# A change to a kernel

A Trainium2 kernel in raw Bass. Each change is traced through the code before it is run; then its result is given, and at the end why.

## The inputs

From the reference program:

~~~python
D_MODEL = 1024
BATCH = 1
SEQ = 512
DEPTH = 2
HEAD_DIM = 64
ATTN_Q_HEADS = D_MODEL // (2 * HEAD_DIM)
ATTN_KV_HEADS = max(1, ATTN_Q_HEADS // 4)
RET_HEADS = D_MODEL // (2 * HEAD_DIM)
ATTN_WIDTH = ATTN_Q_HEADS * HEAD_DIM
KV_WIDTH = ATTN_KV_HEADS * HEAD_DIM
RET_WIDTH = RET_HEADS * HEAD_DIM
MIX_WIDTH = ATTN_WIDTH + RET_WIDTH
IN_SPLITS = (ATTN_WIDTH,
             ATTN_WIDTH + KV_WIDTH,
             ATTN_WIDTH + 2 * KV_WIDTH,
             ATTN_WIDTH + 2 * KV_WIDTH + RET_WIDTH,
             ATTN_WIDTH + 2 * KV_WIDTH + 2 * RET_WIDTH,
             ATTN_WIDTH + 2 * KV_WIDTH + 3 * RET_WIDTH)
IN_WIDTH = ATTN_WIDTH + 2 * KV_WIDTH + 4 * RET_WIDTH
WINDOW = 128
ATTN_BLOCK = 128
RET_CHUNK = 128
ROPE_THETA = 10000.0
RET_THETA = 10000.0
D_FF = ((8 * D_MODEL // 3 + 127) // 128) * 128
LN_EPS = 1e-5
GN_EPS = 1e-6
DEEPNORM_ALPHA = (2 * DEPTH) ** 0.25
DEEPNORM_BETA = (8 * DEPTH) ** -0.25
DEPTH_2 = 1
N_META = 16
A_HEADS = 4
A_DK = 64
def setup_inputs(seed=0):
    out = dict(first_inputs(seed))
    for name, value in second_inputs(seed + 1).items():
        if name != "x":
            out[name + "_2"] = value
    return out
def setup_inputs(seed=0):
    import zlib
    import numpy as np
    out = dict(_drawn_inputs(seed))
    spreads = {}
    factors = {'attn_sinks': 8.0,
     'ffn1_norm_2': 4.47,
     'a_q_norm_2': 5.986,
     'a_k_norm_2': 6.563,
     'a_subln_2': 7.926,
     'b_kv_norm_2': 8.0,
     'b_q_norm_2': 8.0,
     'ffn2_norm_2': 8.0}
    for name, (base, spread) in spreads.items():
        noise = np.random.default_rng([zlib.crc32(name.encode()), seed]).standard_normal(out[name].shape)
        drawn = base * np.exp(spread * noise) if base else spread * noise
        out[name] = __import__('jax').numpy.asarray(drawn.astype(out[name].dtype))
    for name, factor in factors.items():
        out[name] = (out[name] * factor).astype(out[name].dtype)
    return out
~~~

## The kernel

This version passes the check below. Parts that the changes do not touch are left out, as marked.

~~~python
from contextlib import ExitStack
import numpy as np
import concourse.bass as bass
from concourse import mybir
F32 = mybir.dt.float32
F32R = mybir.dt.float32r
ALU = mybir.AluOpType
ACT = mybir.ActivationFunctionType
AX = mybir.AxisListType
P = 128
BIG = 1.0e30
SEQ = 512
META = 16
LEN = META + SEQ
TOK = slice(META, LEN)
# ... lines 16 to 19 left out
KT = D // P
# ... lines 21 to 30 left out
IN_TILES_1 = 22
# ... lines 32 to 44 left out
GROUP = 3
# ... lines 46 to 49 left out
        self.sem, self.by, self.keys, self.told = sem, by, list(keys), 0
        self.value = {k: base + by * (i + 1) for i, k in enumerate(self.keys)}
    def at(self, key):
        return self.sem, self.value[key]
    def inc(self, key):
        assert self.keys[self.told] == key, (self.keys[self.told], key)
        self.told += 1
        return self.sem, self.by
# ... lines 58 to 60 left out
    def inc(self):
        self.count += 1
        return self.sem, 1
# ... lines 64 to 68 left out
    def wait_ge(self, sem, value):
        if self.seen.get(id(sem), 0) < value:
            self.seen[id(sem)] = value
            self.eng.wait_ge(sem, value)
# ... lines 73 to 78 left out
        at = min(range(count + 1 - n), key=lambda a: (max(age[a:a + n]), a))
# ... lines 80 to 118 left out
def build(nc, t):
    ctx = ExitStack()
    with ctx:
        sb = lambda name, shape, dt=F32: ctx.enter_context(nc.sbuf_tensor(name, shape, dt))
        pe, act, dve = Queue(nc.tensor), Queue(nc.scalar), Queue(nc.vector)
        pool, sp = Queue(nc.gpsimd), Queue(nc.sync)
        sems = {}
        def signal(name, keys, by=1):
            keys = list(keys)
            if name not in sems:
                sems[name] = [ctx.enter_context(nc.semaphore(name)), 0]
            sem, base = sems[name]
            sems[name][1] += by * len(keys)
            return Signal(sem, base, keys, by)
# ... lines 133 to 142 left out
        z_sum = sb("z_sum", [P, LEN])
        neg_mean = sb("neg_mean", [P, LEN])
# ... lines 145 to 153 left out
        psum = ctx.enter_context(nc.psum_tensor("psum", [P, 8, 512], F32))
# ... lines 155 to 167 left out
        w_used = signal("w_used", everything)
# ... lines 169 to 213 left out
        def pe_wait_banks(held):
            for sem, value in held:
                pe.wait_ge(sem, value)
# ... lines 217 to 234 left out
        def outs_of(bank, wide, cut=None, part=None):
# ... lines 236 to 241 left out
        def x_operand(entry, part):
            last = entry.parts[-1] if part is None else part
# ... lines 244 to 246 left out
        def pe_group(u0, wide, banks, entry, tiles=GROUP):
# ... lines 248 to 257 left out
        def ffn(tag, u0, wide, entry, leave, group=GROUP, prepare=None):
# ... lines 259 to 374 left out
        class Norm:
            def __init__(self, tag, wide, u_next, ends=True, splits=True):
# ... lines 377 to 383 left out
                if ends:
                    last = [(KT - 1, 0), (KT - 1, 1)]
# ... lines 386 to 449 left out
        class LayerNorm(Norm):
# ... lines 451 to 492 left out
            def dve_part(self, part):
# ... lines 494 to 499 left out
                nc.vector.reciprocal(z_sum[:, c], z_sum[:, c]).then_inc(*self.inverse.inc(part))
            def dve_centre(self, k, part):
                c, n = self.cols[part], self.n(part)
                dve.wait_ge(*self.inverse.at(part))
                nc.vector.scalar_tensor_tensor(
                    x[:, k, c], psum[:, 6 + part, 0:n], -1.0 / D, x[:, k, c],
                    ALU.mult, ALU.add).then_inc(*self.centred.inc((k, part)))
            def dve_scale(self, k, part):
                c = self.cols[part]
                dve.wait_ge(*self.centred.at((k, part)))
                nc.vector.scalar_tensor_tensor(
                    x[:, k, c], x[:, k, c], gain(self.g, k), z_sum[:, c],
                    ALU.mult, ALU.mult).then_inc(*self.scaled.inc((k, part)))
            def dve_lowered(self, k, part):
                self.dve_low(k, part, x[:, k, self.cols[part]], self.moved.at((k, part)))
            def dve_z_last(self, part):
                c = self.cols[part]
                dve.wait_ge(*self.last_done(part))
                nc.vector.tensor_tensor(x[:, KT - 1, c], x[:, KT - 1, c],
                                        self.last_product(part),
                                        ALU.add).then_inc(*self.z.inc((KT - 1, part)))
# ... lines 521 to 550 left out
        class FfnNorm(LayerNorm):
# ... lines 552 to 556 left out
            def pe_after(self, m, p):
                if (m, p) == (EARLY, 0):
                    pe_wait_banks(left[4])
# ... lines 560 to 562 left out
            def pe_last(self, part, at):
                if (part, at) == (0, 1):
                    pe.wait_ge(*self.z.at(EARLY))
                    for p in (0, 1):
                        pe_wait_banks(left[6 + p])
# ... lines 568 to 584 left out
            def dve_before(self, m, bank):
                k = m - 1
                dve.wait_ge(*w_used.at(self.u_down + 3 * k + 2))
                product = psum[:, bank(self.n_up + k), :]
                if k < EARLY:
                    dve.wait_ge(*self.x_before(k))
                    nc.vector.scalar_tensor_tensor(
                        x[:, k, TOK], x[:, k, TOK], self.scale, product,
                        ALU.mult, ALU.add).then_inc(*self.z.inc(k))
                else:
                    dve.wait_ge(*self.shifted.at(k))
                    nc.vector.tensor_tensor(x[:, k, TOK], x[:, k, TOK], product,
                                            ALU.add).then_inc(*self.z.inc(k))
            def dve_after(self, m, p):
                if (m, p) == (EARLY, 1):
                    dve.wait_ge(*self.negated.at(0))
                    for k in range(EARLY, KT):
                        dve.wait_ge(*self.x_before(k))
                        nc.vector.scalar_tensor_tensor(
                            x[:, k, TOK], x[:, k, TOK], self.scale, neg_mean[:, TOK],
                            ALU.mult, ALU.add).then_inc(*self.shifted.inc(k))
                    dve.wait_ge(*self.total.at(EARLY - 1))
                    for k in range(EARLY):
                        dve.wait_ge(*self.z.at(k))
                        nc.vector.tensor_tensor(
                            x[:, k, TOK], x[:, k, TOK], neg_mean[:, TOK],
                            ALU.add).then_inc(*self.shifted.inc(k))
            def pool_sums(self):
                for k in range(1, EARLY):
# ... lines 614 to 616 left out
                    nc.gpsimd.tensor_tensor(
                        z_sum[:, TOK], (x[:, 0] if k == 1 else z_sum)[:, TOK], x[:, k, TOK],
                        ALU.add).then_inc(*self.total.inc(k))
        class RmsNorm(Norm):
            def __init__(self, tag, wide, g, u_next, x_done=None, scale=1.0, ends=True):
                Norm.__init__(self, tag, wide, u_next, ends)
                self.g, self.x_before, self.scale = g, x_done, scale
                self.y = [hid[0], hid[1], neg_mean, square[0]]
# ... lines 625 to 632 left out
            def pe_sums(self):
                pe.wait_ge(*self.sq_total.at(KT - 2))
                for p in (0, 1):
                    pe_wait_banks(left[6 + p])
# ... lines 637 to 648 left out
            def dve_z(self, m, product, done):
# ... lines 650 to 652 left out
                nc.vector.scalar_tensor_tensor(view, product, self.scale, view, ALU.mult,
                                               ALU.add).then_inc(*self.z.inc(m))
            def dve_before(self, m, bank):
                self.dve_z(m - 1, self.product(bank(self.n_up + m - 1)),
                           w_used.at(self.u_down + 3 * m - 1))
            def dve_after(self, m, p):
                pass
            def dve_z_last(self, part):
# ... lines 661 to 663 left out
                nc.vector.scalar_tensor_tensor(
                    x[:, KT - 1, c], self.last_product(part), self.scale, x[:, KT - 1, c],
                    ALU.mult, ALU.add).then_inc(*self.z.inc((KT - 1, part)))
            def act_root(self, part):
                act.wait_ge(*self.summed.at(part))
                nc.scalar.activation(
                    z_sum[:, self.cols[part]], psum[:, 6 + part, 0:self.n(part)], ACT.Sqrt,
                    bias=eps[:, 1:2], scale=1.0 / D).then_inc(*self.root.inc(part))
            def act_out(self, k, part):
                c = self.cols[part]
                act.wait_ge(*self.scaled.at((k, part)))
                nc.scalar.copy(x_hi[:, k, c], self.y[k % 4][:, c]).then_inc(
# ... lines 676 to 689 left out
            def dve_inverse(self, part):
                c = self.cols[part]
                dve.wait_ge(*self.root.at(part))
                nc.vector.reciprocal(z_sum[:, c], z_sum[:, c]).then_inc(*self.inverse.inc(part))
            def dve_scale(self, k, part):
                c = self.cols[part]
                dve.wait_ge(*self.inverse.at(part))
                nc.vector.scalar_tensor_tensor(
                    self.y[k % 4][:, c], x[:, k, c], gain(self.g, k), z_sum[:, c],
                    ALU.mult, ALU.mult).then_inc(*self.scaled.inc((k, part)))
# ... lines 700 to 726 left out
        class BlockNorm(FfnNorm):
# ... lines 728 to 736 left out
            def act_out(self, k, part):
                c, full = self.cols[part], self.spread(part)
                act.wait_ge(*self.scaled.at((k, part)))
# ... lines 740 to 792 left out
            def finish_pool(self):
# ... lines 794 to 796 left out
                for part in (0, 1):
                    full = self.spread(part)
                    for k in range(1, KT):
# ... lines 800 to 802 left out
                        nc.gpsimd.tensor_tensor(
                            sq_sum[:, full], sq_sum[:, full], square[k % 2][:, full],
                            ALU.add).then_inc(*self.total2.inc((k, part)))
# ... lines 806 to 815 left out
        class Output(RmsNorm):
            def __init__(self, x_done):
                RmsNorm.__init__(self, "out", False, None, None, x_done, 0.5)
                self.stored = signal("stored", range(KT + 1), by=16)
# ... lines 820 to 823 left out
            def finish(self):
                self.dve_z_last(0)
                self.dve_z_last(1)
                for m in range(KT - 1):
                    sp.wait_ge(*self.z.at(m))
                    nc.sync.dma_start(t["out"][m * P:(m + 1) * P, :], x[:, m, TOK]).then_inc(
                        *self.stored.inc(m))
                for part in (0, 1):
                    m, c = KT - 1, self.cols[part]
                    sp.wait_ge(*self.z.at((m, part)))
                    nc.sync.dma_start(t["out"][m * P:(m + 1) * P, c.start - META:c.stop - META],
                                      x[:, m, c]).then_inc(*self.stored.inc(m + part))
                sp.wait_ge(*self.stored.at(KT))
        class MixNorm(LayerNorm):
            def __init__(self, tag, g, b, u_next, u_out, x_done):
# ... lines 839 to 841 left out
                self.z_first = signal("z_first", range(KT))
# ... lines 843 to 845 left out
            def dve_first(self, m, product):
                dve.wait_ge(*w_used.at(self.u_out + m))
                dve.wait_ge(*self.x_before(m))
                nc.vector.scalar_tensor_tensor(
                    x[:, m, TOK], x[:, m, TOK], self.scale, product,
                    ALU.mult, ALU.add).then_inc(*self.z_first.inc(m))
            def pool_total(self, m):
                pool.wait_ge(*self.z_first.at(m))
                if m > 1:
                    pool.wait_ge(*self.total.at(m - 1))
                nc.gpsimd.tensor_tensor(
                    z_sum[:, TOK], (x[:, 0] if m == 1 else z_sum)[:, TOK], x[:, m, TOK],
                    ALU.add).then_inc(*self.total.inc(m))
            def act_negate(self, product):
                act.wait_ge(*self.mean_summed.at(0))
                nc.scalar.mul(neg_mean[:, TOK], product,
                              -1.0 / (EARLY * P)).then_inc(*self.negated.inc(0))
            def dve_shift(self, m):
                dve.wait_ge(*self.negated.at(0))
                dve.wait_ge(*self.z_first.at(m))
                if m < EARLY:
                    dve.wait_ge(*self.total.at(EARLY - 1))
                nc.vector.tensor_tensor(x[:, m, TOK], x[:, m, TOK], neg_mean[:, TOK],
                                        ALU.add).then_inc(*self.shifted.inc(m))
            def dve_second(self, m, product):
                dve.wait_ge(*w_used.at(self.u_out + KT + m))
                dve.wait_ge(*self.shifted.at(m))
                nc.vector.tensor_tensor(x[:, m, TOK], x[:, m, TOK], product,
                                        ALU.add).then_inc(*self.z.inc(m))
                if m:
# ... lines 876 to 878 left out
                    nc.vector.tensor_tensor(
                        hid[0][:, TOK], (x[:, 0] if m == 1 else hid[0])[:, TOK], x[:, m, TOK],
                        ALU.add).then_inc(*self.left_sum.inc(m))
            def pe_sums(self):
                pe.wait_ge(*self.left_sum.at(KT - 2))
                for p in (0, 1):
                    pe_wait_banks(left[6 + p])
# ... lines 886 to 894 left out
        def mixer_1(layer, entry, leave):
            u0 = stage_first[f"mix_{layer}"]
            u_out = u0 + IN_TILES_1
# ... lines 898 to 913 left out
            prob = [tensor(f"prob{i}", [P, 4, 2 * P]) for i in range(3)]
            prob_t = [tensor(f"prob_t{i}", [P, 4 * P]) for i in range(2)]
            state = tensor("state", [P, NB - 1, HD])
            v_raw = tensor("v_raw", [P, SEQ])
# ... lines 918 to 924 stand in the diff
            value_tiles = [1] + [8 + 3 * j for j in range(4)]
            gate_tiles = [18 + j for j in range(4)]
            items = [(jp, n) for jp in range(2) for n in range(NB)]
            item_start = [5.35, 6.4, 7.5, 8.9, 10.8, 13.0, 15.2, 17.3]
            ended = lambda tile: GROUP + 0.04 * tile if tile < GROUP else tile + 1.0
            def timetable():
                order = []
                for tile in range(IN_TILES_1):
                    order.append((tile if tile < 1 else max(tile, GROUP + tile * 0.005) + 0.02,
                                  "split", u0 + tile + AHEAD))
                    if tile >= GROUP:
# ... lines 936 to 944 stand in the diff
                              (e + 0.35, "v_made", v)]
                for i, s in enumerate(item_start):
                    order += [(s, "score", i), (s + 0.1, "mask", i), (s + 0.45, "exp", i),
                              (s + 0.95, "denom", i), (s + 1.0, "prob", i),
# ... lines 949 to 951 left out
                for j in range(4):
                    e = 9.0 + 3 * j
                    g = ended(gate_tiles[j])
# ... lines 955 to 965 left out
                for m in range(KT):
                    order += [(22 + m / 2, "first", m),
                              (22 + m / 2 + 0.02, "split", u_out + m + AHEAD),
                              (22.55 + m / 2, "z_first", m)]
# ... lines 970 to 980 left out
            uses = []
            for step, item in order:
                if step == "turn":
                    uses += [((step, (item, kb)), 1) for kb in range(blocks(item))]
# ... lines 985 to 993 stand in the diff
            v_raw_made = signal("v_raw_made", keys("v_raw"))
            v_turned = signal("v_turned", keys("v_turn"))
            v_made = signal("v_made", keys("v_made"))
            scored = signal("scored", keys("score"))
# ... lines 998 to 1026 left out
            gate_made = signal("gate_made", keys("gate"))
# ... lines 1028 to 1030 left out
            rope_loaded = [signal(f"rope_loaded{i}", [0], by=16) for i in range(2)]
            tab_loaded = signal("tab_loaded", [0], by=16)
# ... lines 1033 to 1037 left out
            def pe_wait_side(step, item):
                at, before = banks[step, item]
                for bank, held in before:
                    if held is None:
                        pe_wait_banks(left[bank])
                    else:
                        pe.wait_ge(*bank_readers[held[0]](held[1]))
# ... lines 1045 to 1051 stand in the diff
                    return gate_made.at(gate_tiles.index(tile))
                tile -= IN_TILES_1
                return leave.z_first.at(tile) if tile < KT else leave.z.at(tile - KT)
            def rotary(r):
                if r == 0:
                    return k_a[:], [], rope[:, 0, :], rope[:, 1, :]
                if r < 5:
                    return q_a[:, r - 1, :], [], rope[:, 0, :], rope[:, 1, :]
                j, is_k = divmod(r - 5, 2)
                read = [r_scored.at(j - 2)] if j >= 2 else []
# ... lines 1062 to 1069 left out
            def mixer_pe():
                for i in range(GROUP):
                    pe_wait_banks(left[i])
                pe_group(u0, False, range(GROUP), entry)
                for step, item in order:
                    if step == "product":
                        tile, q = item
                        if q == 0:
                            pe.wait_ge(*tile_reader(tile - GROUP))
                        done = pe_piece(u0 + tile, outs_of(tile % GROUP, False),
                                        x_operand(entry, None), True, True,
                                        [2 * q, 2 * q + 1])
                        if q == 3:
                            done.then_inc(*w_used.inc(u0 + tile))
                    elif step == "v_turn":
                        b = pe_wait_side(step, item)
                        pe.wait_ge(*v_raw_made.at(item))
# ... lines 1087 to 1091 left out
                    elif step == "score":
# ... lines 1093 to 1096 left out
                        pe.wait_ge(*turned.at(1 + 2 * jp + 1))
# ... lines 1098 to 1129 left out
                    elif step == "k_turn":
                        b = pe_wait_side(step, item)
                        pe.wait_ge(*turned.at(6 + 2 * item))
# ... lines 1133 to 1137 left out
                    elif step == "r_score":
                        b = pe_wait_side(step, item)
                        pe.wait_ge(*turned.at(6 + 2 * item))
# ... lines 1141 to 1186 left out
                    elif step == "r_stat":
                        b = pe_wait_side(step, item)
                        pe.wait_ge(*o_squared.at(item))
                        nc.tensor.matmul(psum[:, b, :], half[:], o_sq[:], start=True,
                                         stop=True).then_inc(*o_stat.inc(item))
                    elif step == "first":
                        tile = IN_TILES_1 + item
                        pe.wait_ge(*tile_reader(tile - GROUP))
                        pe_piece(u_out + item, outs_of(tile % GROUP, False), y_operand,
                                 True, True).then_inc(*w_used.inc(u_out + item))
                    elif step == "mean":
                        b = pe_wait_side(step, item)
                        pe.wait_ge(*leave.total.at(EARLY - 1))
                        nc.tensor.matmul(psum[:, b, :], ones[:], z_sum[:, TOK], start=True,
                                         stop=True).then_inc(*leave.mean_summed.inc(0))
            def mixer_act():
# ... lines 1203 to 1216 stand in the diff
                        if item:
                            act.wait_ge(*v_turned.at(item - 1))
                        nc.scalar.copy(v_raw[:], psum[:, tile % GROUP, :]).then_inc(
                            *v_raw_made.inc(item))
                    elif step == "v_made":
# ... lines 1222 to 1227 left out
                        nc.scalar.copy(out[:].rearrange("p n f -> p (n f)"),
# ... lines 1229 to 1240 left out
                    elif step == "p_made":
                        for kb in range(blocks(item)):
# ... lines 1243 to 1245 left out
                            nc.scalar.copy(prob_t[kb][:],
                                           psum[:, banks["turn", (item, kb)][0], :]).then_inc(
                                               *p_made.inc((item, kb)))
                    elif step == "y_high":
                        jp, n = items[item]
                        act.wait_ge(*valued.at(item))
                        nc.scalar.copy(
# ... lines 1253 to 1255 left out
                    elif step == "o_made":
# ... lines 1257 to 1259 left out
                        nc.scalar.copy(o[item % 2], psum[:, banks["r_out", item][0], :]).then_inc(
# ... lines 1261 to 1272 left out
                    elif step == "gate":
                        tile = gate_tiles[item]
                        act.wait_ge(*w_used.at(u0 + tile))
# ... lines 1276 to 1284 stand in the diff
                        act.wait_ge(*r_gated.at(item))
                        act.wait_ge(*w_used.at(u0 + IN_TILES_1 - 1))
                        nc.scalar.copy(x_hi[:, 4 + item, TOK], y_r[:, item, :]).then_inc(
                            *r_high.inc(item))
                    elif step == "negate":
                        leave.act_negate(psum[:, banks["mean", 0][0], :])
            def mixer_dve():
                dve.wait_ge(*tab_loaded.at(0))
                for step, item in order:
                    if step == "split":
# ... lines 1295 to 1311 stand in the diff
                        width = blocks(item) * P
                        st, s = small[item % 2], prob[item % 2][:, :, 0:width]
                        b = banks["score", item][0]
                        dve.wait_ge(*scored.at(item))
                        if item >= 2:
                            dve.wait_ge(*p_turned.at((item - 2, blocks(item - 2) - 1)))
                        nc.vector.scalar_tensor_tensor(
                            s, psum[:, b:b + 2, :].rearrange(
                                "p b (j k) -> p (b j) k", j=2)[:, :, 0:width], HD ** -0.5,
                            table("band")[:, 2 * P - width:].unsqueeze(1).to_broadcast(
                                [P, 4, width]), ALU.mult, ALU.add).then_inc(*masked.inc(item))
# ... lines 1323 to 1331 left out
                        nc.vector.tensor_scalar(st[:, 0:4], st[:, 0:4], -1.0, None,
                                                ALU.mult).then_inc(*topped.inc((item, 2)))
                        dve.wait_ge(*topped.at((item, 2)))
                        nc.vector.tensor_tensor(pair(st[:, 4:8]), sink, pair(st[:, 0:4]),
                                                ALU.add).then_inc(*topped.inc((item, 3)))
                    elif step == "denom":
                        st = small[item % 2]
                        dve.wait_ge(*exped.at(item))
                        nc.vector.tensor_tensor(st[:, 8:12], st[:, 8:12], st[:, 4:8],
                                                ALU.add).then_inc(*summed.inc(item))
# ... lines 1342 to 1353 left out
                    elif step == "k_made":
# ... lines 1355 to 1357 left out
                        nc.vector.tensor_tensor(
# ... lines 1359 to 1361 left out
                            table("w_k")[:, item * P:(item + 1) * P].unsqueeze(1).to_broadcast(
                                [P, NB, P]), ALU.mult).then_inc(*k_made.inc(item))
                    elif step == "decay":
# ... lines 1365 to 1368 left out
                        nc.vector.tensor_tensor(
# ... lines 1370 to 1372 left out
                            table("decay")[:, 2 * item * P:2 * (item + 1) * P].rearrange(
                                "p (s i) -> p s i", s=2).unsqueeze(2).to_broadcast(
                                    [P, 2, NB, P]), ALU.mult).then_inc(*decayed.inc(item))
                    elif step == "state":
# ... lines 1377 to 1382 left out
                        for n in range(1, NB - 1):
                            dve.wait_ge(*stated.at((item, n - 1)))
                            nc.vector.scalar_tensor_tensor(
# ... lines 1386 to 1388 left out
                                ALU.mult, ALU.add).then_inc(*stated.inc((item, n)))
                    elif step == "o_centred":
                        dve.wait_ge(*o_summed.at(item))
                        nc.vector.scalar_tensor_tensor(
                            o[item % 2], psum[:, banks["r_sum", item][0], :], -1.0 / HD,
                            o[item % 2], ALU.mult, ALU.add).then_inc(*o_centred.inc(item))
# ... lines 1395 to 1397 left out
                    elif step == "r_low":
                        dve.wait_ge(*r_high.at(item))
                        nc.vector.tensor_tensor(
                            x_lo[:, 4 + item, TOK], y_r[:, item, :],
                            x_hi[:, 4 + item, TOK].bitcast(F32),
                            ALU.subtract).then_inc(*r_low.inc(item))
                    elif step == "z_first":
                        leave.dve_first(item, psum[:, (IN_TILES_1 + item) % GROUP, :])
                    elif step == "shift":
                        leave.dve_shift(item)
            def mixer_pool():
                pool.wait_ge(*w_used.at(u0 - 1))
# ... lines 1410 to 1412 left out
                nc.gpsimd.dma_start(rope[:, 2:4, :], t["rope"][:, 2:4, :]).then_inc(
                    *rope_loaded[1].inc(0))
                for step, item in order:
                    if step == "split":
# ... lines 1417 to 1425 stand in the diff
                        s = prob[item % 2][:, :, 0:width]
                        pool.wait_ge(*denom.at(item))
                        nc.gpsimd.tensor_tensor(
                            s, s, small[item % 2][:, 8:12].unsqueeze(2).to_broadcast(
                                [P, 4, width]), ALU.mult).then_inc(*prob_made.inc(item))
                    elif step == "weighted":
                        pool.wait_ge(*turned.at(5 + 2 * item))
# ... lines 1433 to 1435 left out
                        nc.gpsimd.tensor_tensor(
                            q_w[item % 2][:].rearrange("p (n c) -> p n c", n=NB),
                            q_r[item % 2][:].rearrange("p (n c) -> p n c", n=NB),
                            table("w_q")[:, item * P:(item + 1) * P].unsqueeze(1).to_broadcast(
                                [P, NB, P]), ALU.mult).then_inc(*weighted.inc(item))
                    elif step == "o_norm":
                        pool.wait_ge(*o_inverse.at(item))
                        nc.gpsimd.tensor_tensor(y_r[:, item, :], o[item % 2], o_sq[:],
                                                ALU.mult).then_inc(*o_normed.inc(item))
                    elif step == "r_gated":
                        pool.wait_ge(*gate_made.at(item))
                        pool.wait_ge(*o_normed.at(item))
                        nc.gpsimd.tensor_tensor(y_r[:, item, :], y_r[:, item, :], raw[item % 2],
                                                ALU.mult).then_inc(*r_gated.inc(item))
# ... lines 1450 to 1468 stand in the diff
            def out_pe():
                for m in range(KT - 1):
                    pe.wait_ge(*tile_reader(IN_TILES_1 + KT + m - GROUP))
                    pe_piece(u_second + m, outs_of(bank(m), False), y_operand, True,
                             True).then_inc(*w_used.inc(u_second + m))
                u = u_second + KT - 1
                pe.wait_ge(*tile_reader(IN_TILES_1 + 2 * KT - 1 - GROUP))
                pe_piece(u, outs_of(leave.last_bank[0], False, MID, 0), y_operand, True,
                         True).then_inc(*leave.half_down.inc(0))
                leave.pe_sums()
                pe_wait_banks(left[leave.last_bank[1]])
                outs = outs_of(leave.last_bank[1], False, MID, 1)
                pe_piece(u, outs, y_operand, True, False, [0, 1])
                leave.pe_late(0)
                pe_piece(u, outs, y_operand, False, True, [2, 3]).then_inc(*w_used.inc(u))
# ... lines 1484 to 1506 left out
            for m in range(KT - GROUP, KT):
# ... lines 1508 to 1511 left out
        hot_loaded = signal("hot_loaded", [0], by=16)
        bias_loaded = signal("bias_loaded", [0], by=16)
        cut_loaded = signal("cut_loaded", [0], by=16)
        looked = signal("looked", [0])
        bias_rows = signal("bias_rows", range(3))
        rows_stored = signal("rows_stored", [0], by=16)
# ... lines 1518 to 1520 left out
        class Prepare:
            def __init__(self):
                self.hot, self.rows = square[0][0:BUCKETS, 0:REL_N], square[1][0:8, 0:REL_N]
                self.table = z_sum[0:BUCKETS, REL_N:REL_N + 8]
                self.cut = z_sum[0:8, 0:REL_N]
# ... lines 1526 to 1548 left out
            def dve(self, step):
                if step == 0:
                    g0 = gain_at["lambda_q1"]
                    nc.vector.tensor_tensor(
                        lam[0:HD, 2:4], gains[0:HD, g0:g0 + 3:2], gains[0:HD, g0 + 1:g0 + 4:2],
                        ALU.mult).then_inc(*lam_steps.inc(0))
# ... lines 1555 to 1563 left out
                    nc.vector.tensor_tensor(self.rows, self.rows, self.cut, ALU.add).then_inc(
# ... lines 1565 to 1572 left out
        class Mix2Norm(RmsNorm):
            def __init__(self, tag, g, u_next, u_out, x_done):
                RmsNorm.__init__(self, tag, False, g, u_next)
                self.u_out, self.u_last, self.first_before = u_out, u_out + 2 * KT - 1, x_done
                self.z_first = signal("z_first", range(KT))
                self.x_before = self.z_first.at
            def dve_first(self, m, product):
                dve.wait_ge(*w_used.at(self.u_out + m))
                dve.wait_ge(*self.first_before(m))
                nc.vector.tensor_tensor(x[:, m, TOK], x[:, m, TOK], product, ALU.add).then_inc(
                    *self.z_first.inc(m))
        def mixer_2(entry, leave):
# ... lines 1585 to 1629 left out
            tmp = [hid[0], hid[1], neg_mean]
            a_s = [(square[0], square[1]), (z_sum, sq_sum)]
# ... lines 1632 to 1641 left out
            ended = lambda tile: GROUP + 0.04 * tile if tile < GROUP else tile + 1.0
# ... lines 1643 to 1651 left out
            def timetable():
                order = []
                for tile in range(IN_TILES_2):
                    order.append((tile if tile < 1 else max(tile, GROUP + tile * 0.005) + 0.02,
                                  "split", u0 + tile + AHEAD))
                    if tile >= GROUP:
# ... lines 1658 to 1719 left out
                for m in range(KT):
                    order += [(24.2 + m / 2, "first", m),
                              (24.22 + m / 2, "split", u_out + m + AHEAD),
                              (24.75 + m / 2, "z_first", m)]
# ... lines 1724 to 1795 left out
            def tile_reader(tile):
                if tile in kind:
                    what, i = kind[tile]
                    return made({"q_i": "q_i", "k_i": "k_i", "w_i": "w_raw", "q": "q_square",
                                 "k": "k_square", "v": "v_raw", "c": "c_square",
                                 "qb": "qb_raw"}[what], i)
                tile -= IN_TILES_2
                return leave.z_first.at(tile) if tile < KT else leave.z.at(tile - KT)
# ... lines 1804 to 1810 left out
            def pe_wait_side(step, item):
                at, before = banks[step, item]
                for b, held in before:
                    if held is None:
                        pe_wait_banks(left[b])
# ... lines 1816 to 1818 left out
            def pe_wait_tile(tile):
                at, before = tile_bank[tile]
                for b, held in before:
                    if held is None:
                        pe_wait_banks(left[b])
                    else:
                        pe.wait_ge(*tile_reader(held))
# ... lines 1826 to 1860 left out
            def mixer_pe():
# ... lines 1862 to 1864 left out
                for step, item in order:
                    if step == "product":
# ... lines 1867 to 1869 left out
                        last = pe_piece(u0 + tile, outs_of(tile_bank[tile][0], wide(tile)),
                                        x_operand(entry, None), True, True, [2 * q, 2 * q + 1])
                        if q == 3:
                            last.then_inc(*w_used.inc(u0 + tile))
                    elif step == "w_turn":
                        b = pe_wait_side(step, item)
                        pe.wait_ge(*made("w_raw", 0))
                        raw = buffer("w", 0)
                        for n in range(NB):
                            last = nc.tensor.transpose(
# ... lines 1880 to 1882 left out
                        last.then_inc(*tell(step, item))
# ... lines 1884 to 1892 left out
                    elif step == "q_stat":
                        b = pe_wait_side(step, item)
                        pe.wait_ge(*made("q_square", item))
                        for n in range(NB):
                            last = nc.tensor.matmul(
# ... lines 1898 to 1901 left out
                    elif step in ("k_stat", "c_stat"):
# ... lines 1903 to 1906 left out
                        for i in range(2):
                            last = nc.tensor.matmul(
# ... lines 1909 to 1915 left out
                    elif step == "v_b":
# ... lines 1917 to 1921 left out
                        for k in range(2):
                            last = nc.tensor.matmul(psum[0:n, b, :], c_fm[:, k, cols],
# ... lines 1924 to 1934 left out
                    elif step == "lat_stat":
# ... lines 1936 to 1938 left out
                        for n in range(NB):
                            last = nc.tensor.matmul(psum[:, b, n:n + 1], sq[:, n * P:(n + 1) * P],
                                                    ones[:, 0:1], start=True, stop=True)
                        last.then_inc(*tell(step, item))
                    elif step == "dots":
# ... lines 1944 to 1949 left out
                        for s in range(2):
                            rows = slice(HD * s, HD * (s + 1))
                            for c, out in two_products(at, s, n):
                                last = nc.tensor.matmul(
# ... lines 1954 to 1956 left out
                    elif step == "a_score":
# ... lines 1958 to 1962 left out
                        for m in range(2):
                            rows = slice(HD * m, HD * (m + 1))
                            for c, out in two_products(at, m, n):
                                last = nc.tensor.matmul(
# ... lines 1967 to 1985 left out
                    elif step in ("a_y_turn", "b_y_turn"):
# ... lines 1987 to 1993 left out
                        for n in range(NB):
                            last = nc.tensor.transpose(psum[:, at, n * P:(n + 1) * P],
                                                       y[:, n * P:(n + 1) * P], ident[:])
                        last.then_inc(*tell(step, item))
                    elif step == "b_score":
# ... lines 1999 to 2003 left out
                        for i, c in enumerate(((0, min(n, 512)), (512, n))[:1 + n // 513]):
                            for k in range(2):
                                last = nc.tensor.matmul(
# ... lines 2007 to 2029 left out
            def mixer_act():
                for step, item in order:
# ... lines 2032 to 2038 left out
                    elif step == "w_raw":
                        act.wait_ge(*w_used.at(u0 + 5))
                        raw = act_wait_buffer("w", 0)
# ... lines 2042 to 2081 left out
                    elif step == "v_raw":
                        tile = head_tile[item] + 2
                        act.wait_ge(*w_used.at(u0 + tile))
                        raw = act_wait_buffer(step, item)
# ... lines 2086 to 2116 left out
                    elif step == "qb_raw":
                        tile = qb_tile + item
                        act.wait_ge(*w_used.at(u0 + tile))
                        raw = act_wait_buffer(step, item)
# ... lines 2121 to 2136 left out
                    elif step == "relu":
# ... lines 2138 to 2143 left out
                        for s in range(2):
                            last = nc.scalar.activation(
# ... lines 2146 to 2148 left out
                    elif step == "a_exp":
                        n, st = keys(a_items[item][1]), a_stat[item % 2]
                        act.wait_ge(*made("a_bias", item))
                        for m in range(2):
                            s = a_s[item % 2][m]
                            last = nc.scalar.activation(
# ... lines 2155 to 2207 left out
            def mixer_dve():
                dve.wait_ge(*edge_loaded.at(0))
                for step, item in order:
# ... lines 2211 to 2228 left out
                    elif step == "c_norm":
# ... lines 2230 to 2233 left out
                        for k in range(2):
                            last = nc.vector.scalar_tensor_tensor(
# ... lines 2236 to 2238 left out
                    elif step == "accumulate":
# ... lines 2240 to 2244 left out
                        for s in range(2):
                            at = b * IDX_HEADS + 2 * i + s
                            if i == s == 0:
                                if b:
                                    dve.wait_ge(*made("keep", b - 1))
                                last = nc.vector.tensor_scalar(
                                    rank[:, 0:n], pos[s][:, 0:n], w_i[:, at:at + 1], None,
                                    ALU.mult)
                            else:
                                dve.wait_ge(*(dve_own.done() if s else made(
                                    "accumulate", (b, i - 1))))
                                last = nc.vector.scalar_tensor_tensor(
# ... lines 2257 to 2261 left out
                    elif step == "rounds":
# ... lines 2263 to 2271 left out
                        for i in range(per_chunk):
# ... lines 2273 to 2276 left out
                            last = nc.vector.match_replace(rank[:, 0:n], best[:, 0:8],
# ... lines 2278 to 2529 left out
        entry = Start()
        for layer in range(DEPTH):
# ... lines 2532 to 2535 left out
            entry = norm
# ... lines 2537 to 2540 left out
            entry = norm
# ... lines 2542 to 2548 left out
            entry = norm
# ... lines 2550 to 2552 left out
        entry = norm
# ... lines 2554 to 2566 left out
    order = [h for j in range(HEADS // 2) for h in (j, HEADS // 2 + j)]
    shape = w.shape
    w = w.reshape(shape[:axis] + (HEADS, HD) + shape[axis + 1:])
    return np.take(w, order, axis=axis).reshape(shape)
# ... lines 2571 to 2602 left out
    at, cols, n = {}, [], 0
    for name, v in parts.items():
        at[name] = (n, n + v.shape[1])
# ... lines 2606 to 2699 left out
~~~

## The check

Each version is built for the chip and then run in the instruction-level simulator with its race detector on. The run must end, and the outputs must be finite and agree with the reference within bounds. A version can fail by a data race, a semaphore race, a deadlock, NaN or inf, wrong values, a read of memory that it has not written, or a refusal by the build. The simulator fills memory that was never written with NaN and refuses most reads of bytes that still belong to an earlier tile.

## Change 1, to the kernel above

~~~diff
--- before.py
+++ after.py
@@ -918,7 +918,7 @@
             o_sq = tensor("o_sq", [P, SEQ])
             small = [tensor(f"small{i}", [P, 16]) for i in range(2)]
             raw = [hid[i][:, TOK] for i in range(2)]
-            swap = [z_sum[:, TOK], neg_mean[:, TOK]]
+            swap = [z_sum[:, TOK], neg_mean[:, TOK], *raw]
             o = [square[i][:, TOK] for i in range(2)]
             table = lambda n: tab[:, t["table_at"][n][0]:t["table_at"][n][1]]
             turned_tiles = [0, 2, 3, 4, 5] + [6 + 3 * j + i for j in range(4) for i in range(2)]
@@ -936,9 +936,8 @@
                         order += [(tile + q / 4, "product", (tile, q)) for q in range(4)]
                 for r, tile in enumerate(turned_tiles):
                     e = ended(tile)
-                    order += [(e + 0.03, "raw", r), (e + 0.08, "swap", r),
-                              (e + 0.12, "cosine", r), (e + 0.9, "sine", r),
-                              (e + 1.25, "turned", r)]
+                    order += [(e + 0.03, "swap", r), (e + 0.4, "cosine", r),
+                              (e + 0.45, "sine", r), (e + 0.75, "turned", r)]
                 for v, tile in enumerate(value_tiles):
                     e = ended(tile)
                     order += [(e + 0.03, "v_raw", v), (e + 0.25, "v_turn", v),
@@ -985,9 +984,7 @@
                 elif step in widths:
                     uses.append(((step, item), widths[step]))
             banks, banks_end = bank_plan(uses, 3, 5)
-            raw_made = signal("raw_made", keys("raw"))
-            swapped = [signal(f"swapped{i}", [(r, c) for r in keys("swap") if r % 2 == i
-                                              for c in range(4)], by=16) for i in range(2)]
+            swapped = signal("swapped", keys("swap"))
             cosine = signal("cosine", keys("cosine"))
             sine = signal("sine", keys("sine"))
             turned = signal("turned", keys("turned"))
@@ -1045,7 +1042,7 @@
                 return at
             def tile_reader(tile):
                 if tile in turned_tiles:
-                    return raw_made.at(turned_tiles.index(tile))
+                    return cosine.at(turned_tiles.index(tile))
                 if tile in value_tiles:
                     return v_raw_made.at(value_tiles.index(tile))
                 if tile in gate_tiles:
@@ -1203,14 +1200,16 @@
                 for step, item in order:
                     if step == "split":
                         act_split(item)
-                    elif step == "raw":
+                    elif step == "swap":
                         tile = turned_tiles[item]
                         act.wait_ge(*w_used.at(u0 + tile))
-                        if item >= 2:
-                            act.wait_ge(*cosine.at(item - 2))
-                            act.wait_ge(*swapped[item % 2].at((item - 2, 3)))
-                        nc.scalar.copy(raw[item % 2], psum[:, tile % GROUP, :]).then_inc(
-                            *raw_made.inc(item))
+                        act.wait_ge(*(turned.at(item - 4) if item >= 4
+                                      else entry.scaled.at((KT - 1, 1))))
+                        for c in range(4):
+                            last = nc.scalar.copy(
+                                swap[item % 4][32 * c:32 * c + 32, :],
+                                psum[32 * (c ^ 1):32 * (c ^ 1) + 32, tile % GROUP, :])
+                        last.then_inc(*swapped.inc(item))
                     elif step == "v_raw":
                         tile = value_tiles[item]
                         act.wait_ge(*w_used.at(u0 + tile))
@@ -1276,9 +1275,7 @@
                         if item >= 2:
                             act.wait_ge(*r_gated.at(item - 2))
                         else:
-                            act.wait_ge(*cosine.at(keys("cosine")[-1]))
-                            act.wait_ge(*swapped[0].at((12, 3)))
-                            act.wait_ge(*swapped[1].at((11, 3)))
+                            act.wait_ge(*turned.at(10 + item))
                         nc.scalar.activation(raw[item % 2], psum[:, tile % GROUP, :],
                                              ACT.Silu).then_inc(*gate_made.inc(item))
                     elif step == "r_high":
@@ -1295,17 +1292,18 @@
                         dve_split(item)
                     elif step == "cosine":
                         out, read, cos, sin = rotary(item)
-                        dve.wait_ge(*raw_made.at(item))
+                        tile = turned_tiles[item]
+                        dve.wait_ge(*swapped.at(item))
                         dve.wait_ge(*rope_loaded[0 if item < 5 else 1].at(0))
                         for sem, value in read:
                             dve.wait_ge(sem, value)
-                        nc.vector.tensor_tensor(out, raw[item % 2], cos, ALU.mult).then_inc(
-                            *cosine.inc(item))
+                        nc.vector.tensor_tensor(out, psum[:, tile % GROUP, :], cos,
+                                                ALU.mult).then_inc(*cosine.inc(item))
                     elif step == "turned":
                         out = rotary(item)[0]
                         dve.wait_ge(*sine.at(item))
                         dve.wait_ge(*cosine.at(item))
-                        nc.vector.tensor_tensor(out, out, swap[item % 2], ALU.add).then_inc(
+                        nc.vector.tensor_tensor(out, out, swap[item % 4], ALU.add).then_inc(
                             *turned.inc(item))
                     elif step == "mask":
                         jp, n = items[item]
@@ -1417,9 +1415,9 @@
                         pool_split(item)
                     elif step == "sine":
                         sin = rotary(item)[3]
-                        pool.wait_ge(*swapped[item % 2].at((item, 3)))
+                        pool.wait_ge(*swapped.at(item))
                         pool.wait_ge(*rope_loaded[0 if item < 5 else 1].at(0))
-                        nc.gpsimd.tensor_tensor(swap[item % 2], swap[item % 2], sin,
+                        nc.gpsimd.tensor_tensor(swap[item % 4], swap[item % 4], sin,
                                                 ALU.mult).then_inc(*sine.inc(item))
                     elif step == "prob":
                         width = blocks(item) * P
@@ -1450,19 +1448,9 @@
                     elif step == "z_total":
                         leave.pool_total(item)
             def mixer_sp():
-                tile = 0
                 for step, item in order:
                     if step == "split":
                         sp_load(item + RAW_SLOTS)
-                    elif step == "swap":
-                        sp.wait_ge(*raw_made.at(item))
-                        sp.wait_ge(*(turned.at(item - 2) if item >= 2
-                                     else entry.scaled.at((KT - 1, 1))))
-                        for c in range(4):
-                            nc.sync.dma_start(
-                                swap[item % 2][32 * c:32 * c + 32, :],
-                                raw[item % 2][32 * (c ^ 1):32 * (c ^ 1) + 32, :]).then_inc(
-                                    *swapped[item % 2].inc((item, c)))
             u_second = u_out + KT
             bank = lambda m: (IN_TILES_1 + KT + m) % GROUP
             leave.last_bank = (bank(KT - 1), 5)
~~~

### Trace

1. The diff, hunk by hunk.
- `swap` grows from two views to four: z_sum, neg_mean, hid[0], hid[1].
- The timetable drops "raw". "swap" is at e+0.03, "cosine" e+0.4, "sine" e+0.45, "turned" e+0.75.
- Semaphores `raw_made`, `swapped0` and `swapped1` become one `swapped`, stepping by 1.
- `tile_reader` returns `cosine.at` for turned tiles.
- ACT makes four 32-partition copies from PSUM bank tile%3 into `swap[item % 4]`.
- The gate waits `turned.at(10 + item)`.
- DVE cosine reads PSUM. `turned` and the Pool sine use index %4.
- SP loses its swap DMAs.

2. Layout of the copies. For c=0, partitions 0-31 come from PSUM 32-63. For c=1, 32-63 come from 0-31. c=2 takes 96-127 and c=3 takes 64-95. The removed DMA used the same `c ^ 1` map on an exact copy of that bank. Both sides have 32 rows and 512 columns. ACT may read PSUM and write SBUF, dim 0 steps one row, and every start is a multiple of 32. Input and output lie in different quadrants. The Trainium skill's partition rule constrains each operand's dim 0 and does not require the two starts to agree. The values come out the same.

3. Does `last.then_inc(*swapped.inc(item))` cover all four copies? Only c=3 signals. The Trainium skill's TensorE page describes ScalarE as strict FIFO, with no reordering, and an increment attached to an engine instruction fires on its completion. The last copy's increment therefore stands behind the other three. Thirteen increments come in item order 0..12, matching `keys("swap")`, so the assertion in `inc` holds.

4. Bank reuse. Bank 0 at tile 0: ACT swap(0) reads after `w_used.at(u0 + 0)`. DVE cosine(0) waits `swapped.at(0)`, so the two readers do not overlap in one bank. PE product (3,0) waits `tile_reader(0)` = cosine(0), which implies swapped(0). Middle trip: tile 9, r=7, bank 0; product 12 waits cosine(7). Last: tile 16, r=12, bank 1; product 19 waits cosine(12). DVE holds no w_used wait of its own, but swapped(item) carries it. No collision remains.

5. Slot reuse, period 4. Items 0..12 use slots 0,1,2,3,0,1,2,3,0,1,2,3,0. swap(4) overwrites z_sum after `turned.at(0)`. That DVE add is slot 0's last reader, and it waits sine(0), Pool's in-place write. swap(8) waits turned(4) and swap(12) waits turned(8). Sine waits swapped, so write, scale and read form a chain.

6. First use of each slot. Items 0..3 wait `entry.scaled.at((KT - 1, 1))` and w_used of their tile. Scaling was z_sum's final read in the entry. neg_mean's last read there is DVE's variance step, ahead of that scaling. Tile 0's products consume every x_hi and x_lo piece, so w_used(u0) stands after those reads. An FFN's hid reads precede the norm's sums. The old raw copies also wrote hid behind w_used alone, and items 2 and 3 now wait for more. The entry's `scaled` was already waited on under that key.

7. Gate against the new slots. Gate 0 writes raw[0], which is swap[2]. Its users are items 2, 6 and 10, and the wait is turned(10). Gate 1 writes raw[1] = swap[3], with users 3, 7 and 11, and the wait is turned(11). Item 12 is on z_sum and does not touch raw. Gates 2 and 3 keep r_gated(0) and r_gated(1). The indices match exactly.

8. End of life for z_sum and neg_mean. Item 12's add is at 17.75 and item 9's is earlier. `pool_total(1)` writes z_sum after z_first(1), on the in-order DVE queue at 23.05, well after turned(12). ACT's negate of neg_mean waits mean_summed, which depends on that total. Both are ordered.

9. Can PE hang now that product 3 waits a later step? Product (3,0) is at 3.0, while cosine(0) is at 3.4 on DVE. DVE steps between are the splits at 3.025, 3.03 and 3.035. If the split for tile 3 needed w_used(u0+3), a cycle would close: PE waits cosine(0), queued behind that split. The split's wait is left out. The timetable puts tile 0's split at 0.02 but tiles 1 and 2 only after 3.0, which fits a need for the preceding tile's w_used. Tile 3's split then needs w_used(u0+2), supplied by `pe_group`. The inference is good but not closed by a printed line.

10. ACT near the same point: swap(0) 3.03, v_raw(0) 3.07, swap(1) 3.11, v_made(0) 3.39. v_made needs v_turn at 3.29 on PE, behind product (3,0). That needs cosine(0), which needs swap(0), already ahead on ACT. PE advances.

11. Later trips. Product 9+3j waits cosine(5+2j) at 7.4+3j, whose `read` list holds r_scored(j-2). For j=2, product 15 waits cosine(9) at 13.4, which needs r_scored(0). r_score(0) needs turned(6), tile 7, at 8.75; its slot is printed only as based on e=9.0, ahead of 13.4. The rest of `read` is left out; it can only concern buffers of pair j-2, six tiles earlier. swap(5) at 7.03 needs turned(1) at 3.83. Gate 1 follows turned(11) at 16.75.

12. Consumers of `turned`: score 0 at 5.35 needs turned(2), now at 4.75. Sine and turned move earlier, so Pool and PE consumers keep forward dependencies. Sine still needs only swapped and the rope load, and rope waits are unchanged.

13. Operands of cosine: one PSUM input [128,512], one SBUF rope row, SBUF output. VectorE may take one PSUM tensor input. The add in `turned` reads only SBUF, all from partition 0. Pool's sine touches only SBUF, never PSUM.

14. Names. No printed line after the diff still uses `raw_made` or `swapped0/1`, and `raw` remains for the gates. Whether another stage calls `signal("swapped")` is left out. Within mixer_1, bases accumulate per layer, and ACT alone increments it. SP now only loads, and swapped on ACT replaces its waits.

15. Weighing. No race, wrong index or illegal operand was found. The riskiest new access is DVE reading the product bank directly while PE wants it again; `return cosine.at(turned_tiles.index(tile))`, with cosine behind `swapped.at(item)`, closes it. What remains is the unseen split wait of step 9. The forecast is that the version will pass, with deadlock as the next possibility.

Verdict before the run: it passes the check (chance of passing: 84 in 100).

### Result

The version passed the check. It also gave the right result on a Trainium2 chip.

## Why change 1 passed

A near version failed with a data race:

~~~text
PsumBankConflict: PSUM bank conflict (core 0): DVE READ(psum) and the earlier Activation READ(psum) both use PSUM bank 0, partitions 0-31, and nothing orders them: the earlier instruction is Activation instruction #175 and engine DVE is only synchronized with Activation instructions through #173.
Prior Instruction I-4191 : ACT TensorCopy out=[dt.float32@z_sum_set+16912:[[528, 32], [1, 512]]] in=[dt.float32@psum_set:[[4096, 32], [1, 512]]] 
Current Instruction I-4487 : DVE TensorTensor wait:S[rope_loaded0]>=16 out=[dt.float32@k_a_0_set:[[512, 128], [1, 512]]] in=[dt.float32@psum_set:[[4096, 128], [1, 512]], dt.float32@rope_0_set:[[2048, 128], [1, 512]]] op=AluOpType.mult  update:S[cosine]++1
~~~

From that version to this one (the hunks that bear on the fault; 6 others are left out):

~~~diff
--- before.py
+++ after.py
@@ -1295,11 +1294,10 @@
                         out, read, cos, sin = rotary(item)
                         tile = turned_tiles[item]
-                        dve.wait_ge(*w_used.at(u0 + tile))
+                        dve.wait_ge(*swapped.at(item))
                         dve.wait_ge(*rope_loaded[0 if item < 5 else 1].at(0))
                         for sem, value in read:
                             dve.wait_ge(sem, value)
                         nc.vector.tensor_tensor(out, psum[:, tile % GROUP, :], cos,
-                                                ALU.mult).then_inc(
-                            *cosine.inc(item))
+                                                ALU.mult).then_inc(*cosine.inc(item))
                     elif step == "turned":
                         out = rotary(item)[0]
~~~

The change most easily breaks where ACT's four copies and DVE's cosine product read the same PSUM bank, `psum[..., tile % GROUP, :]`. `dve.wait_ge(*swapped.at(item))` keeps them apart. `last.then_inc(*swapped.inc(item))` stands on the fourth copy, and ScalarE is a strict FIFO on the skill page, so DVE starts after all four reads. PE refills the bank only after `cosine.at(...)`, which now implies both readers are done.

The near version had `dve.wait_ge(*w_used.at(u0 + tile))` there. That orders DVE behind PE's write but not behind ACT's read. Its message shows this for item 0. I-4191 writes z_sum at 16912 = 32 × 528 + 16, partition 32 and column 16, and reads PSUM partitions 0-31: the copy with c = 1. I-4487 writes `k_a`, the cosine. DVE was synchronized with ACT only through #173, and the copy is #175. The near version's `tile_reader` is not printed; whatever it lists, it guards only PE's refill and not reader against reader.

The deciding rule is in the message and on the PSUM skill page: two engines must not access one bank and quadrant together, two reads included. On the chip the page gives `PSUM_COLLISION` and mostly wrong data in colliding reads; the near version there is not run. Moving cosine from e + 0.12 to e + 0.4 only shifts the issue order.

The trace in hindsight. The forecast was right. Step 4 decided it: `swapped.at(0)` before the cosine read, "so the two readers do not overlap in one bank", with step 3 showing that one increment covers four copies. The recounted figures agree: 13 items, tile 9 at r = 7 in bank 0, tile 16 at r = 12 in bank 1, cosine(0) at 3.4, turned(12) at 17.75, z_first(1) at 23.05. Step 9 rested on the left-out split wait, step 11 on the left-out part of `read`, and step 14 on whether another stage uses the name `swapped`. The pass settles these doubts for the simulator: no deadlock and no race was reported. The correct result on the chip is a separate run.

To carry over. When a second engine starts reading a PSUM bank directly, check that it waits for the other reader's last access as well as for PE's write, because two reads of one bank and quadrant also collide.
